# A change to a kernel

A Trainium2 kernel in raw Bass. Each change is traced through the code before it is run; then its result is given, and at the end why.

## The inputs

From the reference program:

~~~python
D_MODEL = 1024
BATCH = 1
SEQ = 512
DEPTH = 2
MEM_LEN = 256
D_MIX = D_MODEL
GLA_WIDTH = 3 * D_MIX // 8
GLA_HEADS = 4
GLA_DV = GLA_WIDTH // GLA_HEADS
GLA_DK = GLA_DV // 2
GLA_RANK = 16
GLA_TAU = 16.0
GLA_CHUNK = 64
DSA_WIDTH = 3 * D_MIX // 8
DSA_DH = 64
DSA_HEADS = DSA_WIDTH // DSA_DH
IDX_HEADS = 8
IDX_DIM = 64
TOPK_MAX = 256
Q_BLOCK = 128
CONV_CH = D_MIX - GLA_WIDTH - DSA_WIDTH
CONV_WIDTH = 31
NUM_BUCKETS = 32
MAX_DISTANCE = 128
X_HEADS = 4
X_DH = 64
N_GROUPS = 4
EXPERTS_PER_GROUP = 4
N_EXPERTS = N_GROUPS * EXPERTS_PER_GROUP
TOPK_EXPERTS = 2
D_EXPERT = 512
NORM_EPS = 1e-6
IN_SIZES = (GLA_HEADS * GLA_DK, GLA_HEADS * GLA_DK, GLA_WIDTH, GLA_RANK, GLA_WIDTH,
            DSA_WIDTH, DSA_WIDTH, DSA_WIDTH, IDX_HEADS * IDX_DIM, IDX_DIM, IDX_HEADS,
            2 * CONV_CH)
D_IN = sum(IN_SIZES)
kernel_name = "hybrid_gla_dsa_conformer_hmoe"
~~~

The reference program's inputs, by name, type and shape:

~~~text
x: float32 [1, 512, 1024]
mem: float32 [1, 256, 1024]
rel_bias: float32 [32, 6]
norm_mix: float32 [2, 1024]
w_in: float32 [2, 1024, 3416]
gla_wa2: float32 [2, 16, 192]
gla_ba: float32 [2, 192]
gla_onorm: float32 [2, 96]
dsa_qnorm: float32 [2, 64]
dsa_knorm: float32 [2, 64]
conv_w: float32 [2, 31, 256]
conv_b: float32 [2, 256]
conv_ln_g: float32 [2, 256]
conv_ln_b: float32 [2, 256]
w_out: float32 [2, 1024, 1024]
norm_x: float32 [2, 1024]
norm_mem: float32 [2, 1024]
w_cq: float32 [2, 1024, 256]
w_ckv: float32 [2, 1024, 512]
x_qnorm: float32 [2, 64]
x_knorm: float32 [2, 64]
w_co: float32 [2, 256, 1024]
norm_ffn: float32 [2, 1024]
w_rg: float32 [2, 1024, 4]
b_rg: float32 [2, 4]
w_re: float32 [2, 1024, 16]
b_re: float32 [2, 16]
w_gate: float32 [2, 16, 1024, 512]
w_up: float32 [2, 16, 1024, 512]
w_down: float32 [2, 16, 512, 1024]
~~~

## The kernel

This version passes the check below. Parts that the changes do not touch are left out, as marked.

~~~python
from contextlib import ExitStack
import concourse.bass as bass
from concourse import mybir
import numpy as np
F32 = mybir.dt.float32
I32 = mybir.dt.int32
U32 = mybir.dt.uint32
U8 = mybir.dt.uint8
F32R = mybir.dt.float32r
ALU = mybir.AluOpType
ACT = mybir.ActivationFunctionType
AX = mybir.AxisListType.X
P = 128
D, S, L, M = 1024, 512, 2, 256
KD = D // P
NT = S // P
# ... lines 17 to 34 left out
SIZES = dict(gq=GH * GK, gk=GH * GK, gv=GH * GV, lr=RANK, gr=GH * GV, dq=AH * AD, dk=AH * AD, dv=AH * AD,
# ... lines 36 to 40 left out
CHUNKS = [
    [(0, COL["ik"], ID), (ID, COL["lr"], RANK), (ID + RANK, COL["iw"], IH)],
    [(0, COL["iq"], IH * ID)],
    [(0, COL["dq"], AH * AD)],
    [(0, COL["dk"], AH * AD)],
# ... lines 46 to 52 left out
def host_constants():
    p, c = np.arange(P)[:, None], np.arange(P)[None, :]
    ident = (p == c).astype(np.float32)
    same_head = (p // 64 == c // 64).astype(np.float32)
    before = (p < c).astype(np.float32)
# ... lines 58 to 68 left out
    cf = np.concatenate([ident, same_head, before, iota, tok, steps, gated], 1)
# ... lines 70 to 98 left out
def program(nc, A, out):
    ctx = ExitStack()
    with ctx:
        def sb(name, shape, dt=F32):
            return ctx.enter_context(nc.sbuf_tensor(name, shape, dt))
# ... lines 104 to 136 left out
        ident, same_head = cf[:, 0:P], cf[:, P:2 * P]
        before, iota = cf[:, 2 * P:3 * P], cf[:, 3 * P:4 * P]
# ... lines 139 to 143 left out
        psw = ctx.enter_context(nc.psum_tensor("ps", [P, 8 * 512], F32))
        ps = [psw[:, 512 * i:512 * i + 512] for i in range(8)]
# ... lines 146 to 151 left out
        s_const, s_tables, s_line, s_toep, s_ones = (ctx.enter_context(nc.semaphore(n)) for n in (
# ... lines 153 to 162 left out
        sN = {n: sem(n) for n in (
            "proj_done", "proj_out", "dots_done", "heads_in", "rests_in",
            "relu_done", "relu_used", "causal_done", "conv_done", "sq_ready", "sum_done", "sums_root", "normed",
# ... lines 166 to 192 left out
        def engine(eng, own):
            def do(ins, mark=None, wait=True):
                s = sN[mark] if mark else own
                count[s] = count.get(s, 0) + 1
                ins.then_inc(s, 1)
                if wait:
                    eng.wait_ge(s, count[s])
            return do
        def root(do, out, src, n, mark, wait=True):
            do(nc.scalar.activation(out, src, ACT.Sqrt, bias=epst[0:out.shape[0], :], scale=1.0 / n), mark, wait=wait)
        def inverse_roots(act, do, banks, n, summed, mark, rows=P, outs=None):
            for m, bank in enumerate(banks):
                act.wait_ge(sN[summed], m + 1)
                do(nc.scalar.activation(ps[bank][0:rows, :], ps[bank][0:rows, :], ACT.Ln, bias=epst[0:rows, :], scale=1.0 / n))
            for m, bank in enumerate(banks):
                out = outs[m][0:rows, :] if outs else ps[bank][0:rows, :]
                do(nc.scalar.activation(out, ps[bank][0:rows, :], ACT.Exp, scale=-0.5), mark, wait=False)
        place = [-(-nc.sbuf_base // 32) * 32]
        def lay(name, shape, dt=F32):
            t = nc.alloc_sbuf_tensor_at(name, shape, dt, offset=place[0])
            place[0] += 4 * int(np.prod(shape[1:]))
            return t
        slots_at = place[0]
        arena = lay("arena", [P, 6 * SLOT])
        place_of_scratch = place[0]
        scratch = lay("scratch", [P, 7680])
        hT = lay("hT", [P, KD, S])
        place_of_mixg = place[0]
        mixg = lay("mixg", [P, GH, S])
        mixr = lay("mixr", [P, 5, S])
        place_of_sel = place[0]
# ... lines 224 to 229 stand in the diff
        wh = [lay(f"head_{n}", [P, c, w], F32R) for n, c, w in KINDS]
        wl = [lay(f"rest_{n}", [P, c, w], F32R) for n, c, w in KINDS]
        xg = lay("xg", [P, D])
        xh, xl = lay("xg_head", [P, KD, P], F32R), lay("xg_rest", [P, KD, P], F32R)
        he = lay("he", [P, F])
        hh, hl = lay("he_head", [P, F // P, P], F32R), lay("he_rest", [P, F // P, P], F32R)
        yb = lay("yb", [P, D])
        behind = place_of_sel + 4 * (3 * S + KD * LOADED[0])
        hot_rows = nc.alloc_sbuf_tensor_at("hot_rows", [P, NT, P], F32, offset=behind)
        hot = nc.alloc_sbuf_tensor_at("hot", [P, NT, P], F32, offset=behind + 4 * NT * P)
        up = 3 * SLOT
        SPLIT = [2, 3, 4, 5]
        iq_head = nc.alloc_sbuf_tensor_at("iq_head", [P, KD, 512], F32R, offset=place_of_scratch + 4 * 3072)
        hT_head = nc.alloc_sbuf_tensor_at("hT_head", [P, KD, S], F32R, offset=x_at)
        hT_rest = nc.alloc_sbuf_tensor_at("hT_rest", [P, KD, S], F32R, offset=slots_at + 4 * (up + 3072))
        w_head = [nc.alloc_sbuf_tensor_at(f"w_head{i}", [P, KD, 512], F32R, offset=at)
                  for i, at in enumerate((slots_at + 4 * (up + 7168), place_of_mixg))]
        w_rest = [nc.alloc_sbuf_tensor_at(f"w_rest{i}", [P, KD, 512], F32R, offset=slots_at + 4 * SLOT * i) for i in range(NSLOT)]
        ya = [[view(arena, at + D * t, D) for t in range(NT)] for at in (2 * SLOT, up + SLOT)]
        last_raw, last_head, last_rest = (w[:, :, :].rearrange("p (c a) n -> p c (a n)", a=2) for w in (raw[0], wh[0], wl[0]))
        w_first = nc.alloc_sbuf_tensor_at("w_first", [P, KD * LOADED[0]], F32, offset=place_of_sel + 4 * 3 * S)
        rsw = rs[:, :, :].rearrange("p n s -> p (n s)")
        line, onehot = view(rsw, 0, 384, rows=AH), view(rsw, 384, 384, rows=NB)
        def chunk_at(n):
            return view(arena, n % NSLOT * SLOT, KD, 512) if n else view(w_first, 0, KD, LOADED[0])
        def load_chunk(sp, l, n):
            w_in = A["w_in"][l:l + 1].rearrange("o (c p) n -> p (o c) n", p=P)
            for dst, col, width in CHUNKS[n]:
                sp.dma_start(chunk_at(n)[:, :, dst:dst + width], w_in[:, :, col:col + width]).then_inc(s_w[n % NSLOT], 16)
        def gather_rows(gp, k, t):
            gp.indirect_dma_start(out=ya[k][t], out_offset=None, in_=yrows,
# ... lines 261 to 285 left out
        def row_root(act, do, t):
            do(nc.scalar.activation(xg[:, :], x[:, t, :], ACT.Square, accum_out=small[:, t:t + 1]))
            root(do, small[:, 4 + t:5 + t], small[:, t:t + 1], D, "rows_root")
        def row_inverse(dve, do, t, mark=None):
            dve.wait_ge(sN["rows_root"], t + 1)
            do(nc.vector.reciprocal(small[:, 12 + t:13 + t], small[:, 4 + t:5 + t]), mark, wait=mark is None)
        def row_out(dve, do, l, t, q, mark):
            dve.wait_ge(sN["rows_tr"], 2 * t + q + 1)
            at = NPC * l + PC["gmix"] + 4 * q
            do(nc.vector.tensor_tensor(hT[:, 4 * q:4 * q + 4, P * t:P * t + P], ps[4 + q][:, :].rearrange("p (c t) -> p c t", t=P),
                                       vecs[:, at:at + 4].unsqueeze(2).to_broadcast([P, 4, P]), ALU.mult), mark, wait=False)
# ... lines 297 to 308 left out
        for l in range(L):
# ... lines 310 to 316 left out
            wide = [rs[:, 0, :], rs[:, 1, :], sq[:, 0, :], sq[:, 1, :]]
            ik2 = sq[:, 1, :]
# ... lines 319 to 334 left out
            dq, dk = view(scratch, 3072, 3, S), view(scratch, 4608, 3, S)
# ... lines 336 to 362 left out
                return (0, 1, 3)[n % 3]
            JOBS = [(0, 0, ID + RANK + IH, "T", "ik", 0)]
            JOBS += [(1, P * i, P, "T", "iq", i) for i in range(4)]
            JOBS += [(2, P * i, P, "T", "dq", i) for i in range(3)] + [(3, P * i, P, "T", "dk", i) for i in range(3)]
            JOBS += [(4, 0, AH * AD, "tok", "dv", i) for i in range(NT)]
            JOBS += [(5, P * i, P, "T", "gq", i) for i in range(2)] + [(5, 2 * P + P * i, P, "T", "gk", i) for i in range(2)]
            BEFORE_STEPS = len(JOBS)
            JOBS += [(6, P * i, P, "T", "ca", i) for i in range(2)] + [(6, CC + P * i, P, "T", "cg", i) for i in range(2)]
            JOBS += [(7, 0, GH * GV, "tok", "gv", i) for i in range(NT)]
            JOBS += [(None, 0, P, "kt", "kt", i) for i in range(2)]
            JOBS += [(8, 0, P, "T", "gr", 0)] + [(None, 0, P, "upd", "upd", c) for c in range(3)]
            JOBS += [(8, P, P, "T", "gr", 1)] + [(None, 0, GV, "o", "o", h) for h in range(2)]
            JOBS += [(8, 2 * P, P, "T", "gr", 2)] + [(None, 0, GV, "o", "o", h) for h in range(2, GH)]
            NJ = len(JOBS)
            def k_of(chunk):
                return chunk % NSLOT
            def chunks_loaded(chunk):
                return 16 * sum(len(CHUNKS[c]) for c in range(k_of(chunk), chunk + 1, NSLOT))
            def done(name):
                return max(n for n, j in enumerate(JOBS) if j[4] == name) + 1
            DEST = dict(iq=lambda i: iq[:, i, :],
                        ca=lambda i: cin[:, i, CW - 1:], cg=lambda i: csig[:, i, :], dq=lambda i: dq[:, i, :],
                        dk=lambda i: dk[:, i, :], dv=lambda i: dv[:, i, :], gq=lambda i: gq[:, i, :],
                        gk=lambda i: gk[:, i, :], gv=lambda i: gv[:, i, :], gr=lambda i: gr[:, i, :],
                        kt=lambda i: kdecT[:, :, i, :])
            AFTER_IDX = done("iq")
            STEPS = [(i, h) for i in range(NT) for h in range(AH)]
# ... lines 390 to 395 stand in the diff
            parts, pace = [], 0.0
            for n in range(BEFORE_STEPS, NJ):
                for c in range(KD if JOBS[n][0] is not None else 1):
                    parts.append((n, c))
            total = sum(LENGTH[JOBS[n][4]] for n, c in parts)
            work_of, left, spent = [], list(parts), 0.0
            for n in range(NS):
                pace += EARLY_US if n < EARLY else (total - EARLY * EARLY_US) / (LAST_FILLED - EARLY)
                mine = []
                while left and (spent < pace or n == NS - 1) and not (JOBS[left[0][0]][4] == "o" and n < FIRST_O):
                    mine.append(left.pop(0))
                    spent += LENGTH[JOBS[mine[-1][0]][4]]
                work_of.append(mine)
            def ended_in(n):
                return [j for j, c in work_of[n] if c == (KD if JOBS[j][0] is not None else 1) - 1]
            def step_of(job):
                return next(n for n in range(NS) if job in ended_in(n))
            PRODUCTS = [None] + [(v, e) for v in range(NLEV) for e in range(2)]
            NP = len(PRODUCTS)
            FACTORED = step_of(done("cg") - 1) + 1
            STATES = step_of(done("upd") - 1) + 1
            FIRST_TAP, LAST_TAP, MEAN = step_of(done("cg") - 1) + 1, 21, 22
            def taps_of(n):
                a, b = (max(0, min(2 * CW, 2 * CW * (m - FIRST_TAP) // (LAST_TAP + 1 - FIRST_TAP))) for m in (n, n + 1))
                return range(a, b)
            def head_rows(h):
                pieces = [(r, 32, (GV * h + r) // P, (GV * h + r) % P) for r in range(0, GV, 32)]
# ... lines 423 to 426 left out
            def _(sp):
# ... lines 428 to 437 left out
                for n in range(NSLOT, len(CHUNKS)):
                    sp.wait_ge(sN["proj_done"], max(m for m, j in enumerate(JOBS) if j[0] == n - NSLOT) + 1)
                    load_chunk(sp, l, n)
                    if n == NSLOT and l == 0:
                        sp.wait_ge(s_line, 2)
                        sp.dma_start(bline.rearrange("(h j) -> h j", j=384), line).then_inc(s_toep, 16)
                        sp.wait_ge(s_toep, 16)
                        sp.dma_start(skew[0:P * AH * 384].rearrange("(p i) -> p i", p=P),
                                     bass.AP(tensor=bline.tensor, offset=0, ap=[[0, P], [1, AH * 384]])).then_inc(s_toep, 16)
                        sp.wait_ge(s_toep, 32)
                        sp.dma_start(bfar[:, :], A["rel_bias"][NB - 1:NB, :].to_broadcast([P, AH]))\
                          .then_inc(s_toep, 16)
                        sp.dma_start(toep[:, :, :], bass.AP(tensor=skew.tensor, offset=P - 1,
                                                            ap=[[AH * 384 - 1, P], [384, AH], [1, 2 * P]])).then_inc(s_toep, 16)
# ... lines 452 to 463 left out
                sp.dma_start(view(arena, 0, GC, D), w[:, 0:GC, :]).then_inc(sN["wo_in"], 16)
                sp.dma_start(wo[KD - 1], w[:, KD - 1, :]).then_inc(sN["wo_in"], 16)
                sp.wait_ge(sN["proj_done"], NJ)
                sp.dma_start(mem, A["mem"][0].rearrange("(n p) d -> p n d", p=P)).then_inc(sN["mem_in"], 16)
                sp.wait_ge(sN["pv_done"], NS)
                sp.dma_start(wckv, layer("w_ckv").rearrange("o (c p) n -> p (o c) n", p=P)).then_inc(sN["wckv_in"], 16)
                if l == 0:
                    sp.wait_ge(s_zero, 32)
            @block.tensor
            def _(pe):
                if l == 0:
                    pe.wait_ge(s_const, 16)
                    for t in range(NT):
                        row_turned(pe, t)
                        idle_products(2)
                pe.wait_ge(sN["rows_hT"], NT)
                pe.wait_ge(sN["rows_hA"], NT)
                def split_project(n):
                    chunk, col, width, kind, name, i = JOBS[n]
                    wl = w_rest[k_of(chunk)]
                    if chunk == 1:
                        wh = iq_head
                        pe.wait_ge(sN["heads_in"], 3 + i)
                        if i:
                            pe.wait_ge(sN["rests_in"], i)
                    else:
# ... lines 490 to 496 stand in the diff
                        if kind == "T":
                            o, at = ps[n % 2][0:width, :], slice(col, col + width)
                            pairs = ((wh[:, c, at], hT_head[:, c, :]), (wl[:, c, at], hT_head[:, c, :]), (wh[:, c, at], hT_rest[:, c, :]))
                        else:
                            o, at, tile = ps[n % 2][:, 0:width], slice(col, col + width), slice(P * i, P * i + P)
                            pairs = ((hT_head[:, c, tile], wh[:, c, at]), (hT_head[:, c, tile], wl[:, c, at]), (hT_rest[:, c, tile], wh[:, c, at]))
                        for a, (lhs, rhs) in enumerate(pairs):
                            last = nc.tensor.matmul(o, lhs, rhs, start=(c == 0 and a == 0), stop=(c == KD - 1 and a == 2))
                    last.then_inc(sN["proj_done"], 1)
                def project(n, chunks=range(KD)):
                    chunk, col, width, kind, name, i = JOBS[n]
                    k = chunk % NSLOT
                    first = JOBS.index(next(j for j in JOBS if j[0] == chunk))
                    if n == first and 0 in chunks:
                        pe.wait_ge(s_w[k], 16 * sum(len(CHUNKS[c]) for c in range(k, chunk + 1, NSLOT)))
                    if n >= 2 and 0 in chunks:
                        pe.wait_ge(sN["proj_out"], n - 1)
                    w = chunk_at(chunk)
                    if chunk == 1 or chunk in SPLIT:
                        split_project(n)
                        return
                    for c in chunks:
                        if kind == "T":
                            last = nc.tensor.matmul(ps[n % 2][0:width, :], w[:, c, col:col + width], hT[:, c, :],
                                                    start=(c == 0), stop=(c == KD - 1))
                        else:
# ... lines 523 to 571 left out
                            k = lev[v % 2][r, h // 2, P * c:P * c + P]
                            q = k.rearrange("p (n w) -> p n w", w=2 * HALVES[v])[:, :, HALVES[v]:]
                            last = nc.tensor.matmul(o, k, q, start=True, stop=True)
                    last.then_inc(sN["lev_mm"], 1)
                for n in range(done("ik") + 1):
                    project(n)
                if l == 0:
                    pe.wait_ge(s_tables, 64)
                    nc.tensor.matmul(ps[4][0:AH, 0:384], small[0:NB, 56:56 + AH], onehot, start=True, stop=True)\
                      .then_inc(s_line, 1)
                pe.wait_ge(sN["proj_out"], done("ik"))
                for i in range(2):
                    nc.tensor.matmul(ps[6 + i][:, :], wa2[:, i, :], lrT, start=True, stop=True).then_inc(sN["a_done"], 1)
                for i in range(NT):
                    last = nc.tensor.transpose(ps[5][:, (RANK + IH) * i:(RANK + IH) * (i + 1)], lrwT[:, P * i:P * i + P],
                                               ident[0:RANK + IH, 0:RANK + IH])
                last.then_inc(sN["iw_t"], 1)
                for n in range(done("ik") + 1, AFTER_IDX):
                    project(n)
                pe.wait_ge(sN["proj_out"], AFTER_IDX)
                pe.wait_ge(sN["sig_abs"], 2)
                pe.wait_ge(sN["iw_out"], 1)
                for n, (i, h) in enumerate(DOTS):
                    if n >= 4:
                        pe.wait_ge(sN["relu_done"], n - 3)
                    r = pair_rows(h, ID)
                    nc.tensor.matmul(ps[4 + n % 4][:, 0:P * (i + 1)], iq[r, h // 2, P * i:P * i + P],
# ... lines 599 to 608 stand in the diff
                for n in range(AFTER_IDX + 7, BEFORE_STEPS):
                    project(n)
                pe.wait_ge(sN["normed"], 6)
                pe.wait_ge(sN["proj_out"], done("dv"))
                def logits(n):
                    i, h = STEPS[n]
                    r = pair_rows(h, AD)
                    if n >= 2:
                        pe.wait_ge(sN["lg_out"], n - 1)
                    nc.tensor.matmul(ps[4 + n % 2][:, 0:P * (i + 1)], dq[r, h // 2, P * i:P * i + P],
                                     dk[r, h // 2, 0:P * (i + 1)], start=True, stop=True).then_inc(sN["lg_done"], 1)
                def turn(n):
                    i, h = STEPS[n]
                    pe.wait_ge(sN["p_norm"], n + 1)
                    if n >= 2:
                        pe.wait_ge(sN["pt_out"], n - 1)
                    for j in range(i + 1):
                        last = nc.tensor.transpose(ps[6 + n % 2][:, P * j:P * j + P], lg[:, n % 2, P * j:P * j + P], ident)
                    last.then_inc(sN["pt_done"], 1)
                def values(n):
                    i, h = STEPS[n]
                    pe.wait_ge(sN["pt_out"], n + 1)
                    if h == 0 and i:
                        pe.wait_ge(sN["tile_out"], i)
                    for j in range(i + 1):
                        last = nc.tensor.matmul(ps[3][pair_rows(h, AD), P * (h // 2):P * (h // 2) + P],
# ... lines 635 to 687 left out
            def _(act):
                do = engine(act, ca_)
                if l == 0:
                    act.dma_start(cf[:, :], A["cf"]).then_inc(s_const, 16)
                    act.dma_start(wa2s[:, :, :], A["wa2"].rearrange("r (l i c) -> r l i c", l=L, i=2)).then_inc(s_tables, 16)
                    act.wait_ge(s_ones, 3)
# ... lines 694 to 697 left out
                def evacuate(n):
                    chunk, col, width, kind, name, i = JOBS[n]
                    act.wait_ge(sN["proj_done"], n + 1)
                    if kind == "o":
                        for r, rows, c, at in head_rows(i):
                            last = nc.scalar.activation(mixg[at:at + rows, c, :], ps[n % 2][r:r + rows, :], ACT.Copy)
                        last.then_inc(sN["proj_out"], 1)
                        if i:
                            act.wait_ge(sN["proj_out"], n + 1)
                            do(nc.scalar.activation(wide[i - 1], mixg[:, i - 1, :], ACT.Square), "squares", wait=False)
                        return
                    if kind == "upd":
                        act.wait_ge(sN["at_zero"], 2)
                        src = ps[n % 2][:, 0:384].rearrange("p (i d) -> p i d", i=2)
                        for e in range(2):
                            at = (slice(64 * e, 64 * e + GK), slice(0, 2), slice(GV * e, GV * e + GV))
                            last = nc.scalar.activation(st[at[0], i, at[1], at[2]], src[at], ACT.Copy)
# ... lines 715 to 720 left out
                    nc.scalar.activation(DEST[name](i), src, ACT.Copy, scale=scale).then_inc(sN["proj_out"], 1)
# ... lines 722 to 724 left out
                def rows_head():
# ... lines 726 to 729 left out
                    for c in (slice(0, 4), slice(4, KD)):
                        nc.scalar.activation(hT_head[:, c, :], hT[:, c, :], ACT.Copy).then_inc(sN["heads_in"], 1)
                def iq_heads():
                    act.wait_ge(s_w[1], chunks_loaded(1))
                    for i in range(4):
                        at = slice(P * i, P * i + P)
                        nc.scalar.activation(iq_head[:, :, at], chunk_at(1)[:, :, at], ACT.Copy).then_inc(sN["heads_in"], 1)
                def chunk_head(m):
                    chunk, w = SPLIT[m], LOADED[SPLIT[m]]
                    act.wait_ge(s_w[k_of(chunk)], chunks_loaded(chunk))
                    if m == 1:
                        act.wait_ge(sN["dots_done"], len(DOTS))
                    if m >= 2:
                        act.wait_ge(sN["proj_done"], done(("dq", "dk")[m - 2]))
                    nc.scalar.activation(w_head[m % 2][:, :, 0:w], chunk_at(chunk)[:, :, 0:w], ACT.Copy).then_inc(sN["heads_in"], 1)
                rows_head()
                iq_heads()
                act.wait_ge(sN["proj_done"], 1)
                nc.scalar.activation(lrwT, ps[0][ID:ID + RANK + IH, :], ACT.Copy)
                for r in range(0, P, ID):
                    last = nc.scalar.activation(ik2[r:r + ID, :], ps[0][0:ID, :], ACT.Copy)
                last.then_inc(sN["proj_out"], 1)
                evacuate(done("ik"))
                chunk_head(0)
                for i in range(2):
                    act.wait_ge(sN["a_done"], i + 1)
                    act.wait_ge(sN["sig_abs"], i + 4)
                    do(nc.scalar.activation(ld[:, i, :], b[:, i, :], ACT.Abs))
                    do(nc.scalar.activation(ld[:, i, :], ld[:, i, :], ACT.Exp, scale=-1.0))
                    do(nc.scalar.activation(ld[:, i, :], ld[:, i, :], ACT.Ln, bias=ones[:, 0:1]), "sig_ln")
                for n in range(done("ik") + 1, AFTER_IDX):
                    evacuate(n)
                act.wait_ge(sN["b_ready"], 2)
                for n, (i, h) in enumerate(DOTS):
                    act.wait_ge(sN["dots_done"], n + 1)
                    if n >= 4:
                        act.wait_ge(sN["relu_used"], n - 3)
                    nc.scalar.activation(relu[:, n % 4, 0:P * (i + 1)], ps[4 + n % 4][:, 0:P * (i + 1)], ACT.Relu,
                                         scale=ID ** -0.5).then_inc(sN["relu_done"], 1)
                chunk_head(1)
                for n in range(6):
                    evacuate(AFTER_IDX + n)
# ... lines 772 to 778 stand in the diff
                evacuate(AFTER_IDX + 6)
                for n in range(6):
                    act.wait_ge(sN["sum_done"], n + 1)
                    e, by = (epsq, float(AD)) if n < 3 else (epst, 1.0)
                    do(nc.scalar.activation(ps[QK_SUMS[n]], ps[QK_SUMS[n]], ACT.Ln, bias=e[:, :], scale=by / AD))
                evacuate(AFTER_IDX + 7)
                for n in range(6):
                    do(nc.scalar.activation(ps[QK_SUMS[n]], ps[QK_SUMS[n]], ACT.Exp, scale=-0.5), "sums_root", wait=False)
                for n in range(AFTER_IDX + 8, BEFORE_STEPS):
                    evacuate(n)
                def exps(n):
                    i, h = STEPS[n]
                    act.wait_ge(sN["lg_out"], n + 1)
                    s = lg[:, n % 2, 0:P * (i + 1)]
                    nc.scalar.activation(s, s, ACT.Exp, bias=small[:, 8 + n % 2:9 + n % 2],
                                         accum_out=small[:, 10 + n % 2:11 + n % 2]).then_inc(sN["exp_done"], 1)
                def turned(n):
                    i, h = STEPS[n]
                    act.wait_ge(sN["pt_done"], n + 1)
                    if n >= 2:
                        act.wait_ge(sN["pv_done"], n - 1)
                    nc.scalar.activation(pT[:, n % 2, 0:P * (i + 1)], ps[6 + n % 2][:, 0:P * (i + 1)], ACT.Copy)\
                      .then_inc(sN["pt_out"], 1)
                def tile_output(i):
                    act.wait_ge(sN["pv_done"], AH * (i + 1))
                    nc.scalar.activation(mixr[:, 0:3, P * i:P * i + P], ps[3][:, 0:3 * P].rearrange("p (c t) -> p c t", t=P),
                                         ACT.Copy).then_inc(sN["tile_out"], 1)
                def level_decays(v):
# ... lines 807 to 810 left out
                    do(nc.scalar.activation(d[:, :, :half], d[:, :, :half], ACT.Exp, scale=-1.0), "lev_e", wait=False)
                exps(0)
                for n in range(NS):
# ... lines 814 to 818 left out
                    if n == FACTORED:
                        act.wait_ge(sN["el_done"], 1)
                        do(nc.scalar.activation(kdec, kdec, ACT.Exp, scale=-1.0), "decays", wait=False)
                        do(nc.scalar.activation(qexp, b, ACT.Exp), "decays", wait=False)
# ... lines 823 to 827 left out
                for i in range(2):
                    act.wait_ge(sN["cen_done"], i + 1)
                    do(nc.scalar.activation(csq[:, i, :], mixr[:, 3 + i, :], ACT.Square), "squares", wait=False)
                tile_output(NT - 1)
                for j in range(GC):
                    act.wait_ge(sN["osum"], j + 1)
                    do(nc.scalar.activation(ps[4 + j], ps[4 + j], ACT.Ln, bias=epst[:, :], scale=1.0 / GV), wait=False)
                act.wait_ge(sN["conv_sums"], 2)
                do(nc.scalar.activation(ps[2], ps[2], ACT.Ln, bias=epst[:, :], scale=1.0 / CC))
                for j in range(GC):
                    do(nc.scalar.activation(wide[j], ps[4 + j], ACT.Exp, scale=-0.5), "roots", wait=False)
                do(nc.scalar.activation(ps[2], ps[2], ACT.Exp, scale=-0.5), "roots", wait=False)
                act.wait_ge(sN["proj_out"], NJ)
                for j in range(GC):
                    do(nc.scalar.activation(gr[:, j, :], gr[:, j, :], ACT.Silu), "gr_ready", wait=False)
                for i in range(2):
                    act.wait_ge(sN["cnorm"], i + 1)
                    do(nc.scalar.activation(mixr[:, 3 + i, :], mixr[:, 3 + i, :], ACT.Silu, scale=pc("clg", i), bias=pc("clb", i)), "gr_ready",
                       wait=False)
            @block.vector
            def _(dve):
                do = engine(dve, cv_)
                if l == 0:
                    nc.vector.memset(ones[:, :], 1.0).then_inc(s_ones, 1)
                    nc.vector.memset(epst[:, :], EPS).then_inc(s_ones, 1)
                    nc.vector.memset(epsq[:, :], AD * EPS).then_inc(s_ones, 1)
                    dve.wait_ge(s_ones, 3)
                    dve.wait_ge(s_const, 16)
# ... lines 856 to 866 left out
                def rows_rests(c):
                    do(nc.vector.tensor_tensor(hT_rest[:, c, :], hT[:, c, :], hT_head[:, c, :].bitcast(F32), ALU.subtract), "sig_abs", wait=False)
# ... lines 869 to 871 left out
                do(nc.vector.tensor_tensor(w_rest[1][:, :, 0:P], chunk_at(1)[:, :, 0:P], iq_head[:, :, 0:P].bitcast(F32), ALU.subtract), "sig_abs",
                   wait=False)
# ... lines 874 to 884 left out
                for i in range(2):
                    dve.wait_ge(sN["sig_ln"], i + 1)
                    do(nc.vector.scalar_tensor_tensor(b[:, i, :], b[:, i, :], 0.0, ld[:, i, :], ALU.min, ALU.subtract))
# ... lines 888 to 909 left out
                for n in range(6):
                    t = (dq if n < 3 else dk)[:, n % 3, :]
                    dve.wait_ge(sN["sums_root"], n + 1)
                    do(nc.vector.scalar_tensor_tensor(t, t, pc("dqn" if n < 3 else "dkn"), ps[QK_SUMS[n]][:, :], ALU.mult, ALU.mult),
# ... lines 914 to 941 left out
                def differences(v):
# ... lines 943 to 946 left out
                    do(nc.vector.tensor_tensor(halves(lev[v % 2], half), bv, bv[:, :, half - 1:half].to_broadcast([P, 2 * S // (2 * half), 2 * half]),
                                               ALU.subtract), "lev_d")
# ... lines 949 to 968 left out
                def decay_to_end():
                    dve.wait_ge(sN["proj_out"], done("cg"))
                    bc = halves(b, P // 2)
                    do(nc.vector.tensor_tensor(halves(kdec, P // 2), bc, bc[:, :, P - 1:P].to_broadcast([P, 2 * NT, P]), ALU.subtract), "el_done")
# ... lines 973 to 1003 left out
                        states()
                    for m in taps_of(n):
                        conv_tap(m)
                    if n == LAST_TAP:
                        do(nc.vector.memset(small[:, 60:61], 0.0), "conv_done")
                dve.wait_ge(sN["conv_sums"], 1)
                for i in range(2):
                    do(nc.vector.scalar_tensor_tensor(mixr[:, 3 + i, :], ps[2], -1.0 / CC, mixr[:, 3 + i, :], ALU.mult, ALU.add), "cen_done")
                for j in range(GC):
                    dve.wait_ge(sN["roots"], j + 1)
                    do(nc.vector.scalar_tensor_tensor(mixg[:, j, :], mixg[:, j, :], pc("onorm", j), wide[j], ALU.mult, ALU.mult))
                dve.wait_ge(sN["roots"], GC + 1)
                for i in range(2):
                    do(nc.vector.tensor_tensor(mixr[:, 3 + i, :], mixr[:, 3 + i, :], ps[2], ALU.mult), "cnorm")
                for j in range(GC):
                    dve.wait_ge(sN["gr_ready"], j + 1)
                    do(nc.vector.tensor_tensor(mixg[:, j, :], mixg[:, j, :], gr[:, j, :], ALU.mult), "odone")
            @block.gpsimd
            def _(gp):
                do = engine(gp, cp_)
                def iq_rest(i):
                    at = slice(P * i, P * i + P)
                    gp.wait_ge(sN["heads_in"], 3 + i)
                    nc.gpsimd.tensor_tensor(w_rest[1][:, :, at], chunk_at(1)[:, :, at], iq_head[:, :, at].bitcast(F32), ALU.subtract)\
                      .then_inc(sN["rests_in"], 1)
                def chunk_rest(m):
                    gp.wait_ge(sN["heads_in"], 7 + m)
# ... lines 1031 to 1036 stand in the diff
                if l == 0:
                    gp.wait_ge(s_toep, 64)
                for i in range(NT):
                    gp.wait_ge(sN["relu_used"], IH * (i + 1))
# ... lines 1041 to 1048 stand in the diff
                    gp.wait_ge(sN["lev_e"], v + 1)
                    d = halves(lev[v % 2], half)[:, :, :half]
                    do(nc.gpsimd.tensor_tensor(d, halves(gk, half)[:, :, :half], d, ALU.mult), "lev_k")
                for n, (i, h) in enumerate(STEPS):
                    if n >= 2:
                        gp.wait_ge(sN["lg_out"], n - 1)
                    if h == 0:
                        gp.wait_ge(sN["sel_done"], i + 1)
                    near = 2 if i else 1
                    w0 = P * (i + 1 - near)
                    if w0:
                        do(nc.gpsimd.tensor_scalar(bm[:, n % 2, 0:w0], sel[:, i, 0:w0], bfar[:, h:h + 1], None, ALU.add))
                    do(nc.gpsimd.tensor_tensor(bm[:, n % 2, w0:P * (i + 1)], sel[:, i, w0:P * (i + 1)],
                                               toep[:, h, 2 * P - P * near:2 * P], ALU.add), "bm_done")
                    if n == 1:
                        gp.wait_ge(sN["proj_out"], done("gk"))
                        do(nc.gpsimd.memset(AT, 0.0), "at_zero")
                        do(nc.gpsimd.tensor_tensor(lev[1], gq, gk, ALU.mult), "lev_k")
                    if n >= 4 and n % 2 == 0 and (n - 4) // 2 < NLEV:
                        level_keys((n - 4) // 2)
                    if n == STATES - 1:
                        gp.wait_ge(sN["proj_done"], done("kt"))
                        do(nc.gpsimd.memset(st, 0.0), "at_zero")
            def part(q, j):
                n = KINDS[q][1] // 2
                return slice(n * j, n * j + n)
            def split(q, j, n):
# ... lines 1076 to 1094 left out
            def weights_head(act, q, n, before):
                for j in range(2):
# ... lines 1097 to 1099 left out
                    nc.scalar.activation(wh[q][:, part(q, j), :], raw[q][:, part(q, j), :], ACT.Copy).then_inc(s_head[q], 1)
            def weights_rest(dve, q, j, n):
                dve.wait_ge(s_head[q], 2 * n + j)
                c = part(q, j)
                nc.vector.tensor_tensor(wl[q][:, c, :], raw[q][:, c, :], wh[q][:, c, :].bitcast(F32), ALU.subtract).then_inc(s_split[q], 1)
            def rows_head(act, half, n, again=True):
# ... lines 1106 to 1108 left out
                for c in range(4 * half, 4 * half + 4):
                    last = nc.scalar.activation(xh[:, c, :], ps[4 + half][:, P * (c % 4):P * (c % 4) + P], ACT.Copy, scale=pc("gffn", c))
                last.then_inc(sN["blk_xh"], 1)
            def rows_rest(dve, half, n):
                dve.wait_ge(sN["blk_xh"], 2 * n - 1 + half)
                for c in range(4 * half, 4 * half + 4):
                    last = nc.vector.scalar_tensor_tensor(xl[:, c, :], ps[4 + half][:, P * (c % 4):P * (c % 4) + P], pc("gffn", c),
                                                          xh[:, c, :].bitcast(F32), ALU.mult, ALU.subtract)
# ... lines 1117 to 1157 left out
            def _(pe):
# ... lines 1159 to 1195 left out
                def head_sums(n):
                    pe.wait_ge(sN["sq_ready"], NORMS + n + 1)
                    nc.tensor.matmul(ps[X_SUMS[n]], same_head, sq[:, n % 2, :], start=True, stop=True)\
# ... lines 1199 to 1325 left out
            def _(act):
# ... lines 1327 to 1329 left out
                def squares(m, rows, t):
                    do(nc.scalar.activation(xn[:, m % 2, :], rows[:, t, :], ACT.Square, accum_out=small[:, m - MM:m - MM + 1]))
# ... lines 1332 to 1339 left out
                def head_squares(n, src):
# ... lines 1341 to 1343 left out
                    do(nc.scalar.activation(sq[:, n % 2, :], src, ACT.Square), "sq_ready", wait=False)
                for n in range(3):
                    head_squares(n, ps[(4, 2, 3)[n]])
                for n in range(3):
                    act.wait_ge(sN["sum_done"], NORMS + n + 1)
                    do(nc.scalar.activation(wide[n], ps[X_SUMS[n]], ACT.Ln, bias=epst[:, :], scale=1.0 / XD), wait=False)
                lns = count[ca_]
                for n in range(3):
                    act.wait_ge(ca_, lns - 2 + n)
                    do(nc.scalar.activation(wide[n], wide[n], ACT.Exp, scale=-0.5), "sums_root", wait=False)
                act.wait_ge(sN["cp_done"], 4)
                do(nc.scalar.activation(cv, ps[5].rearrange("p (i n) -> p i n", i=2), ACT.Copy), "cp_out", wait=False)
# ... lines 1356 to 1364 left out
                def turned(t):
# ... lines 1366 to 1368 left out
                    do(nc.scalar.activation(cpT[t % 2].rearrange("p j h t -> p (j h t)"), psw[:, 6 * 512:8 * 512], ACT.Copy), "c_pto", wait=False)
                def tile_output(t):
# ... lines 1371 to 1373 left out
                    do(nc.scalar.activation(coT[t % 2], ps[0][:, 2 * P * (t % 2):2 * P * (t % 2) + 2 * P].rearrange("p (c t) -> p c t", t=P),
                                            ACT.Copy), "c_o", wait=False)
                def row_squares(t):
                    act.wait_ge(sN["x_cross"], 2 * t + 2)
                    do(nc.scalar.activation(xnf[t], x[:, t, :], ACT.Square, accum_out=small[:, 44 + t:45 + t]))
                def first_head(j):
                    act.wait_ge(s_raw[0][j], 16)
                    nc.scalar.activation(wh[0][:, part(0, j), :], raw[0][:, part(0, j), :], ACT.Copy).then_inc(s_head[0], 1)
# ... lines 1382 to 1401 left out
                for t in range(NT):
                    do(nc.scalar.activation(xnf[t], x[:, t, :], ACT.Copy, scale=small[:, 52 + t:53 + t]), "f_xn", wait=False)
                act.wait_ge(sN["r_lin"], 1)
                do(nc.scalar.activation(rout[:, :, 24:28], rout[:, :, 24:28], ACT.Exp), "r_exp", wait=False)
# ... lines 1406 to 1410 left out
            def _(dve):
# ... lines 1412 to 1519 left out
                do(V.tensor_tensor(R(24, 28), R(0, 4), spread(R(40, 41), 4), ALU.subtract))
                do(V.tensor_tensor(R(44, 45), R(43, 44), R(42, 43), ALU.subtract), "r_lin")
# ... lines 1522 to 1524 left out
                for t in range(NT):
                    do(V.tensor_scalar(one_first[:, t, :], iota, rout[:, t, 100:101], rout[:, t, 80:81], ALU.is_equal, ALU.mult),
                       "r_one" if t == NT - 1 else None, wait=False)
# ... lines 1528 to 1536 left out
                w = sq[0:1, :, :].rearrange("p a b -> p (a b)")[:, 0:NBC * E].rearrange("p (b e) -> p b e", e=E)
# ... lines 1538 to 1543 left out
                do(V.tensor_tensor(exc, cum, nbk, ALU.subtract))
# ... lines 1545 to 1568 left out
            def _(gp):
                for t in range(NT):
                    gp.wait_ge(s_hr[t], 16)
                gp.wait_ge(sN["slots_done"], 1)
                gp.indirect_dma_start(out=xg[:, :], out_offset=None, in_=hrows,
# ... lines 1574 to 1609 left out
            def _(gp):
                def gather():
                    gp.indirect_dma_start(out=xg[:, :], out_offset=None, in_=hrows,
                                          in_offset=bass.IndirectOffsetOnAxis(ap=idx[:, :], axis=0)).then_inc(s_ga[l], 16)
                def rest(n):
                    gp.wait_ge(s_head[2], 2 * n)
                    c = part(2, 0)
                    nc.gpsimd.tensor_tensor(wl[2][:, c, :], raw[2][:, c, :], wh[2][:, c, :].bitcast(F32), ALU.subtract)\
                      .then_inc(s_split[3], 1)
                def rows(n, copied):
                    gp.wait_ge(sN["x_free"], n - 1)
                    gp.nop(nofuse=True)
                    nc.gpsimd.tensor_copy(idx[:, :], slot_tok[:, bass.ds(n - 1, 1)]).then_inc(sN["idx"], 1)
                    gp.wait_ge(sN["idx"], copied)
                    gp.nop(nofuse=True)
                    gather()
                with gp.Fori(1, last_two_out(gp)) as k:
                    rows(k + 2, k)
                    rest(k)
                last, second_last = block_count(gp), last_two_out(gp)
                rest(second_last)
                gp.wait_ge(s_head[2], 2 * last)
                c = part(2, 0)
                nc.gpsimd.tensor_tensor(last_rest[:, c, :], last_raw[:, c, :], last_head[:, c, :].bitcast(F32), ALU.subtract)\
                  .then_inc(s_split[3], 1)
                gp.wait_ge(s_ys, 16 * last)
                gp.wait_ge(*split(2, 1, second_last))
                gp.wait_ge(s_used[1], last)
                gp.nop(nofuse=True)
                for t in range(NT):
                    gather_rows(gp, LOW, t)
                    gather_rows(gp, HIGH, t)
# ... lines 1642 to 1725 left out
            def _(act):
# ... lines 1727 to 1730 left out
                def h_head(n):
                    act.wait_ge(sN["blk_htr"], n)
                    nc.scalar.activation(hh[:, :, :], ps[6][:, :].rearrange("p (c t) -> p c t", t=P), ACT.Copy)                          .then_inc(sN["blk_hh"], 1)
                def outputs(n):
                    act.wait_ge(s_used[2], n)
                    act.wait_ge(s_ys, 16 * n)
                    nc.scalar.activation(yb[:, 0:512], ps[2][:, :], ACT.Copy).then_inc(sN["y_read"], 1)
# ... lines 1738 to 1740 left out
                def second_half(do, t):
                    act.wait_ge(sN["rows_tr"], 2 * t + 2)
                    at = NPC * (l + 1) + PC["gmix"]
                    for c in range(4, KD):
                        ins = nc.scalar.activation(hT[:, c, P * t:P * t + P], ps[5][:, P * (c - 4):P * (c - 4) + P], ACT.Copy,
                                                   scale=vecs[:, at + c:at + c + 1])
                    do(ins, "rows_hA", wait=False)
# ... lines 1748 to 1754 left out
                nc.scalar.activation(hot[:, :, :], ps[7].rearrange("p (t n) -> p t n", n=P), ACT.Copy).then_inc(sN["hot_in"], 1)
# ... lines 1756 to 1770 left out
                for j in range(2):
                    act.wait_ge(s_raw[0][j], 16 * last + 16)
                    nc.scalar.activation(last_head[:, part(2, j), :], last_raw[:, part(2, j), :], ACT.Copy).then_inc(s_head[2], 1)
# ... lines 1774 to 1779 left out
                for q in range(2):
                    act.wait_ge(s_used[2], last + q)
                    nc.scalar.activation(yb[:, 512 * q:512 * q + 512], ps[2 + q], ACT.Copy).then_inc(sN["y_read"], 1)
                if l + 1 < L:
                    do = engine(act, ca_)
                    for t in range(NT):
# ... lines 1786 to 1789 left out
                        if t < 2:
                            act.wait_ge(sN["rows_inv"], t + 1)
                            do(nc.scalar.activation(xn[:, t % 2, :], x[:, t, :], ACT.Copy, scale=small[:, 12 + t:13 + t]), "rows_xn", wait=False)
                    second_half(do, NT - 1)
            @block.vector
            def _(dve):
                dve.sem_inc(sN["y_read"], 2)
                def h_rest(n):
                    dve.wait_ge(sN["blk_hh"], n)
                    nc.vector.tensor_tensor(hl[:, :, :], ps[6][:, :].rearrange("p (c t) -> p c t", t=P), hh[:, :, :].bitcast(F32),
                                            ALU.subtract).then_inc(sN["blk_hl"], 1)
# ... lines 1801 to 1816 left out
                def gates_made(do):
# ... lines 1818 to 1837 left out
                    do(V.tensor_scalar(R(147, 148), R(141, 142), first_of_last, None, ALU.subtract))
                    do(V.scalar_tensor_tensor(early.unsqueeze(2), R(147, 148), 0.0, gates[:, :, 1:2], ALU.is_lt, ALU.mult))
                    for t in range(NT):
                        do(V.tensor_scalar(hot_rows[:, t, :], iota, rout[:, t, 147:148], None, ALU.is_equal),
                           "hot_one" if t == NT - 1 else None, wait=False)
# ... lines 1843 to 1856 left out
                def scaled(do, t):
# ... lines 1858 to 1860 left out
                    do(nc.vector.tensor_scalar(xn[:, t % 2, :], x[:, t, :], small[:, 12 + t:13 + t], None, ALU.mult), "rows_xn", wait=False)
                def rest_last(c):
                    nc.vector.tensor_tensor(last_rest[:, c, :], last_raw[:, c, :], last_head[:, c, :].bitcast(F32), ALU.subtract)\
# ... lines 1864 to 1907 left out
~~~

## The check

Each version is built for the chip and then run in the instruction-level simulator with its race detector on. The run must end, and the outputs must be finite and agree with the reference within bounds. A version can fail by a data race, a semaphore race, a deadlock, NaN or inf, wrong values, a read of memory that it has not written, or a refusal by the build. The simulator fills memory that was never written with NaN and refuses most reads of bytes that still belong to an earlier tile. The race detector takes semaphore waits and drains, with what follows from them, as order. Queue order serves between TensorE's matmuls and transposes, except in the row-tile case below; on another engine it does not order a compute instruction's write after an earlier compute instruction's read, whatever the distance. It also counts as data races, when nothing orders them, two engines on one PSUM bank and 32-partition quadrant, reads included; two matmuls from different row tiles of one tiling mode into one bank and quadrant; and two Pool instructions in which different Q7 cores both read or both write the same 16 partitions, the cores being counted from each operand's start partition. A wait on an engine's compute instruction covers its earlier compute instructions. Most reads of SBUF or PSUM bytes last written under another tensor's name are refused, padding included.

## Change 1, to the kernel above

~~~diff
--- before.py
+++ after.py
@@ -224,6 +224,10 @@
         sel = lay("sel", [P, NT, S])
         sq = lay("sq", [P, 2, S])
         rs = lay("rs", [P, 2, S])
+        sq_at = place_of_sel + 4 * NT * S
+        sq_head = nc.alloc_sbuf_tensor_at("sq_head", [P, 2, S], F32R, offset=sq_at + 4 * 2 * S)
+        sq_rest = nc.alloc_sbuf_tensor_at("sq_rest", [P, 2, S], F32R, offset=sq_at)
+        same_head_r = nc.alloc_sbuf_tensor_at("same_head_r", [P, P], F32R, offset=place_of_scratch + 4 * 2048)
         KINDS = (("w_gate", KD, F), ("w_up", KD, F), ("w_down", F // P, D))
         place[0] = slots_at + 3 * 4 * SLOT
         raw = [view(arena, i * SLOT, c, w) for i, (_, c, w) in enumerate(KINDS)]
@@ -390,6 +394,7 @@
             NS = len(STEPS)
             DOTS = [(i, h) for i in range(NT) for h in range(IH)]
             QK_SUMS = [2, 3, 4, 5, 6, 7]
+            SQ_R = [6, 7, 8, 10, 11, 12]
             NORMS = len(QK_SUMS)
             LENGTH = dict(ca=0.87, cg=0.87, gr=0.87, gv=0.65, kt=0.6, upd=0.7, o=1.5)
             EARLY, EARLY_US, LAST_FILLED, FIRST_O = 4, 6.5, 22, 18
@@ -490,7 +495,7 @@
                         m = SPLIT.index(chunk)
                         wh = w_head[m % 2]
                         pe.wait_ge(sN["heads_in"], 7 + m)
-                        pe.wait_ge(sN["rests_in"], 4 + m)
+                        pe.wait_ge(sN["rests_in"], (4, 5, 9, 13)[m])
                     for c in range(KD):
                         if name == "iq" and i == 0 and c % 4 == 0:
                             pe.wait_ge(sN["sig_abs"], 3 if c else 2)
@@ -599,10 +604,13 @@
                                      ik2[r, 0:P * (i + 1)], start=True, stop=True).then_inc(sN["dots_done"], 1)
                 def head_sum(n):
                     pe.wait_ge(sN["sq_ready"], n + 1)
-                    nc.tensor.matmul(ps[QK_SUMS[n]][:, :], same_head, sq[:, n % 2, :], start=True, stop=True)\
+                    nc.tensor.matmul(ps[QK_SUMS[n]][:, :], same_head_r[:, :], sq_head[:, n % 2, :], start=True, stop=False)
+                    pe.wait_ge(sN["rests_in"], SQ_R[n])
+                    nc.tensor.matmul(ps[QK_SUMS[n]][:, :], same_head_r[:, :], sq_rest[:, n % 2, :], start=False, stop=True)\
                       .then_inc(sN["sum_done"], 1)
                 project(AFTER_IDX)
                 pe.wait_ge(sN["relu_done"], len(DOTS))
+                pe.wait_ge(s_ones, 4 + l)
                 for n in range(6):
                     project(AFTER_IDX + 1 + n)
                     head_sum(n)
@@ -772,7 +780,8 @@
                     act.wait_ge(sN["proj_out"], AFTER_IDX + n + 1)
                     if n >= 2:
                         act.wait_ge(sN["sum_done"], n - 1)
-                    do(nc.scalar.activation(sq[:, n % 2, :], (dq if n < 3 else dk)[:, n % 3, :], ACT.Square), "sq_ready", wait=False)
+                    do(nc.scalar.activation(sq[:, n % 2, :], (dq if n < 3 else dk)[:, n % 3, :], ACT.Square))
+                    do(nc.scalar.activation(sq_head[:, n % 2, :], sq[:, n % 2, :], ACT.Copy), "sq_ready", wait=False)
                     if n == 2:
                         chunk_head(2)
                 chunk_head(3)
@@ -1031,6 +1040,9 @@
                     k, w = k_of(SPLIT[m]), LOADED[SPLIT[m]]
                     nc.gpsimd.tensor_tensor(w_rest[k][:, :, 0:w], chunk_at(SPLIT[m])[:, :, 0:w], w_head[m % 2][:, :, 0:w].bitcast(F32),
                                             ALU.subtract).then_inc(sN["rests_in"], 1)
+                if l == 0:
+                    gp.wait_ge(s_const, 16)
+                nc.gpsimd.tensor_copy(same_head_r[:, :], same_head).then_inc(s_ones, 1)
                 for i in range(1, 4):
                     iq_rest(i)
                 chunk_rest(0)
@@ -1041,8 +1053,17 @@
                     s = sel[:, i, P * i:P * i + P]
                     do(nc.gpsimd.affine_select(out=s, in_=s, pattern=[[-1, P]], compare_op=ALU.is_ge, fill=NEG, base=0,
                                                channel_multiplier=1), "causal_done")
-                for m in range(1, len(SPLIT)):
-                    chunk_rest(m)
+                def square_rest(n):
+                    gp.wait_ge(sN["sq_ready"], n + 1)
+                    nc.gpsimd.tensor_tensor(sq_rest[:, n % 2, :], sq[:, n % 2, :], sq_head[:, n % 2, :].bitcast(F32), ALU.subtract)\
+                      .then_inc(sN["rests_in"], 1)
+                chunk_rest(1)
+                for n in range(3):
+                    square_rest(n)
+                chunk_rest(2)
+                for n in range(3, 6):
+                    square_rest(n)
+                chunk_rest(3)
                 def level_keys(v):
                     half = HALVES[v]
                     gp.wait_ge(sN["proj_out"], done("gk"))
~~~

### Trace

1. Hunks in order.
 - Layout: `sq_head` (F32R, 2xS) at `sq_at + 4*2*S`, `sq_rest` (F32R, 2xS) at `sq_at`, `same_head_r` (128x128) at scratch word 2048.
 - Constants: `SQ_R = [6, 7, 8, 10, 11, 12]`.
 - `split_project`: the `rests_in` thresholds become `(4, 5, 9, 13)[m]`.
 - `head_sum`: two matmuls into `QK_SUMS[n]`, a new `rests_in` wait between them, and a wait `s_ones >= 4 + l` ahead of the loop.
 - ScalarE: the square now waits on its own semaphore, then a Copy into `sq_head` raises `sq_ready`.
 - GpSimd start: a copy of `same_head` into `same_head_r`, raising `s_ones`, behind `s_const` when l is 0.
 - GpSimd later: `square_rest` calls placed between `chunk_rest(1..3)`.

2. Addresses. `sel` takes 4 * NT * S = 8192 bytes per partition, and `sq` follows directly, so `sq_at` is the address of `sq`. `sq_rest` therefore lies exactly on `sq`, and `sq_head` lies 4096 bytes later, exactly on `rs`. Does the in-place subtraction destroy something still needed? `square_rest(n)` reads `sq[:, n%2]` and `sq_head[:, n%2]` and writes the same half as `sq_rest`. `sq_head` was made before `sq_ready` rose, so nobody reads that square afterwards. ScalarE rewrites the half at n+2 only after `sum_done >= n+1`, which the second matmul of head_sum n raises. The names agree: PE reads `sq_rest` bytes that GpSimd wrote as `sq_rest`. This overlay is sound.

3. Counts on `rests_in`. `iq_rest` 1..3 gives 1 to 3, `chunk_rest(0)` gives 4, `chunk_rest(1)` gives 5, squares 0..2 give 6, 7, 8, `chunk_rest(2)` gives 9, squares 3..5 give 10, 11, 12, and `chunk_rest(3)` gives 13. `SQ_R` and `(4, 5, 9, 13)` match exactly.

4. Is there a cycle? PE runs dq0, then dq1 with head_sum 0, dq2 with head_sum 1, dk0 with head_sum 2. Chunk 3 is m=1 and needs `rests_in` 5, which GpSimd gives after the causal loop. head_sum 0 needs 6, hence `sq_ready` 1, which ScalarE gives after evacuating dq0. head_sum 3 needs 10, hence `chunk_rest(2)`, hence `heads_in` 9 from `chunk_head(2)`, which waits for `proj_done` of dq; dq is already past. At n=5, PE projects dv0 with thresholds 9 and 9, then needs 12 for head_sum 5. `chunk_head(3)` waits for dk, which PE projected at n=4. No cycle appears.

5. Arithmetic and legality. `same_head` holds zeros and ones, so a rounded copy is exact, and head plus rest restores the square. GpSimd touches only SBUF here. The matmul pair uses start=True, stop=False and then start=False, stop=True on one bank, with no other group opened there between them. ScalarE's square is now followed by a wait before the Copy reads it, because `do` waits by default. These points close.

6. `same_head_r` at scratch words 2048 to 2175 stays below `dq` and `iq_head` at 3072. Other users of those words are in left-out lines, so their overlap cannot be settled here.

7. `sq_head` on `rs`: who else uses those bytes in layer 0? `line, onehot = view(rsw, 0, 384, rows=AH), view(rsw, 384, 384, rows=NB)`. PE reads `onehot` before the dots. The sync queue reads `line` by `sp.dma_start(bline..., line).then_inc(s_toep, 16)`. ScalarE writes `sq_head[:, 0, :]`, words 0 to 511, right after evacuating dq0. Is that ordered after the DMA's read? The GpSimd wait `s_toep >= 64` precedes `chunk_rest(1)`, which gates dk, but dq0 needs only `rests_in` 4, given before that wait. `chunk_head(1)` waits for chunk 3, whose load was issued before the `line` DMA; the Trainium skill's DMA page says that two DMAs on one queue are not ordered in completion. The printed lines give no order from that DMA to ScalarE's first `sq_head` write. A data race is possible here, subject to left-out VectorE lines.

8. Now `s_ones`. VectorE in layer 0 raises it three times, by memsets of `ones`, `epst` and `epsq`, and waits `dve.wait_ge(s_ones, 3)`. ScalarE has `act.wait_ge(s_ones, 3)`. The added fourth increment comes from GpSimd. Could it arrive before the third memset? GpSimd's program in this block is printed from `do = engine(gp, cp_)` to the copy: only function definitions and `gp.wait_ge(s_const, 16)` stand ahead of it. `s_const` is raised by ScalarE's first DMA of `cf`, which ScalarE issues before its own `s_ones` wait. Hence no path leads from the memsets to GpSimd's increment.

9. By values: two memsets plus the GpSimd copy also make 3. Then `act.wait_ge(s_ones, 3)` can pass with `epsq` unwritten. The Trainium skill's overview says that engines run in parallel with their own instruction streams and synchronise only through semaphores, so the usual speed of a small memset against a DMA gives no order. The wait for 3 can be met by different sets of increments, which is what a semaphore race is.

10. Does a later wait mend it? PE's `4 + l` needs all four in layer 0 and five in layer 1, which is sound, but it lies far behind the early waits and does not order GpSimd's increment against them. In layer 1 the memsets are under `if l == 0`, so only layer 0 is exposed.

11. Ranking. The unordered increment of `s_ones` follows wholly from printed lines, holds on every schedule as a missing order, and sits at the very start of layer 0. The `line` overlay is met much later and leans on unseen lines. The forecast is a failure by a semaphore race on `s_ones`, with the data race on `rs` as the next candidate.

Verdict before the run: it fails with a semaphore race (chance of passing: 10 in 100).

### Result

The version failed with a semaphore race.

~~~text
SemaphoreRace: Pool (I-2840) increments semaphore 104:ones_set from 3 to 4 and is not ordered after Activation (I-1397)'s wait for it >= 3, which can be met by DVE (I-1876) (incremented it to 1), DVE (I-1877) (incremented it to 2), DVE (I-1878) (incremented it to 3) and also by DVE (I-1876) (incremented it to 1), DVE (I-1877) (incremented it to 2) and this update: on hardware the wait may pass after either.
~~~

## Trying a fix

Steps 8 and 9 found this: the Pool increment I-2840 is the added `tensor_copy`, I-1876 to I-1878 are VectorE's memsets, and I-1397 is `act.wait_ge(s_ones, 3)`. GpSimd must follow all three memsets. Step 7's missing order on `line` is likely a second fault and is mended too.

~~~diff
--- before.py
+++ after.py
@@ -776,4 +776,6 @@
                                          scale=ID ** -0.5).then_inc(sN["relu_done"], 1)
                 chunk_head(1)
+                if l == 0:
+                    act.wait_ge(s_toep, 16)
                 for n in range(6):
                     evacuate(AFTER_IDX + n)
@@ -1043,4 +1045,5 @@
                 if l == 0:
                     gp.wait_ge(s_const, 16)
+                    gp.wait_ge(s_ones, 3)
                 nc.gpsimd.tensor_copy(same_head_r[:, :], same_head).then_inc(s_ones, 1)
                 for i in range(1, 4):
~~~

GpSimd's increment now follows the three memset increments that the early waits count, so only they can meet 3; PE's `4 + l` keeps its counts. The wait for `s_toep` 16 puts ScalarE's first `sq_head` write behind the read of `line`; SP issues the later `s_toep` increments after its own wait for 16. Neither wait appears to close a cycle. Unseen users of scratch words 2048 to 2175 and of `rs` remain the main risk. Chance of passing: 77 in 100.

The patched version failed with a data race.

~~~text
RaceCondition: Single-core race (core 0)
WRITE(same_head_r_59) without proper synchronization with prior op READ(rest_w_gate_63) which is PE instruction #2630, but this WRITE is only synchronized with PE instructions through #2622.
Prior Instruction I-4643 :  PE Matmult out=[dt.float32@ps_set+1024:[[4096, 128], [1, 512]]] in=[dt.float32r@rest_w_gate_63_set+2048:[[4096, 128], [1, 512]], dt.float32r@he_head_70_set+256:[[512, 128], [1, 128]]] start_tensor_calc=False stop_tensor_calc=False tile_size=(128, 128) tile_position=(0, 0) 
Current Instruction I-7794 :  PL TensorCopy out=[dt.float32r@same_head_r_59_set:[[128, 128], [1, 128]]] in=[dt.float32@cf_set+128:[[1250, 128], [1, 128]]]  update:S[ones_set]++1
~~~

### A second try, on top of the first

The `s_ones` race is gone; a fault that it hid now shows. Layer 1's copy, I-7794, writes `same_head_r` over bytes of `rest_w_gate`, whose PE read I-4643 is number 2630, while GpSimd is ordered only behind PE's 2622. With its `he_head` operand, that read is likely layer 0's last down product through `last_rest`. The added copy heads GpSimd's block, and in layer 1 nothing printed stands before it. A repair must put it behind PE's last blocks. `iq_rest` already waits for `heads_in`, which ScalarE raises after `second_half(do, NT - 1)` waited for `rows_tr` 8. PE likely raises that count after the expert products, whose results the rows contain. Moving the copy behind the `iq_rest` loop uses that order without another wait.

~~~diff
--- before.py
+++ after.py
@@ -1043,10 +1043,10 @@
                     nc.gpsimd.tensor_tensor(w_rest[k][:, :, 0:w], chunk_at(SPLIT[m])[:, :, 0:w], w_head[m % 2][:, :, 0:w].bitcast(F32),
                                             ALU.subtract).then_inc(sN["rests_in"], 1)
+                for i in range(1, 4):
+                    iq_rest(i)
                 if l == 0:
                     gp.wait_ge(s_const, 16)
                     gp.wait_ge(s_ones, 3)
                 nc.gpsimd.tensor_copy(same_head_r[:, :], same_head).then_inc(s_ones, 1)
-                for i in range(1, 4):
-                    iq_rest(i)
                 chunk_rest(0)
                 if l == 0:
~~~

The copy now follows `heads_in` 6, and through ScalarE's `rows_tr` wait PE's expert products of layer 0. Counts on `rests_in` and `s_ones` stay. PE first needs the copy after the dots, and `iq_rest` does not depend on it, so no cycle arises. What remains is another unseen user of the scratch words, or layer 1's use of `rs`, which the run had not yet reached when it stopped. Chance of passing: 80 in 100.

The patched version passed the check.

The pass shows that the added waits and the move together remove both reported faults; the patched version was not run on a chip. The change is kept whole. In the moved place `gp.wait_ge(s_ones, 3)` is redundant: `heads_in` already puts the copy after ScalarE's wait for 3, and so after the three memsets. No run tested the `s_toep` wait alone, and the path through `rows_tr` guesses at left-out lines.

## Why change 1 failed

For a wait for at least a count, an increment that it did not count is safe when it is ordered after the wait, or after the increments that the wait counted. Before the change only the memsets raised `s_ones` in the printed code.

The second fault has its own rule: where two names share bytes, a write through one on GpSimd needs an order after PE's last read through the other, in every layer. Before the change, GpSimd's first printed write in the block stood behind `heads_in`.

On a chip the wrong set would leave only `epsq` unwritten, since VectorE is strict FIFO. Its printed reader comes after `sum_done`, behind later VectorE work through `sig_abs`, so the printed lines show no harm (not run).

The trace in hindsight. The forecast was right, and steps 8 and 9 decided it; both hold.

The `rests_in` counts of step 3 recount to 4, 5, 9, 13 and 6, 7, 8, 10, 11, 12.

Step 6 left the scratch words open, and the second fault lay there. Its statement that the other users of those words are in left-out lines is false for `wl`: the printed lines set `place[0] = slots_at + 3 * 4 * SLOT` and lay `wh` and `wl` from there, in the arena's second half and on into `scratch`, and the message names `rest_w_gate`, which is `wl[0]`. The exact words need `SLOT` and `F`, whose values are left out. Step 10 speaks of the semaphore alone; no step asked what orders the copy's write in layer 1.

Step 11 named `rs` as the next candidate. No run tested that overlay without an added wait: try 1 had already put one before the first `sq_head` write in layer 0. Step 7's point on the load order of chunk 3 needs `NSLOT`, whose value is left out.

To carry over. When a change adds an increment to an existing semaphore, list every wait that does not count it and check, for each, whether the new increment is ordered after that wait or after the increments that the wait counted; if it is neither, check whether the old count can be met by a different set, as it could here. When an added instruction writes bytes that another name also uses, check its order after the earlier uses in every layer too.
